# A change to a kernel

A Trainium2 kernel in raw Bass. Each change is traced through the code before it is run; then its result is given, and at the end why.

## The inputs

From the reference program:

~~~python
D_MODEL = 1024
BATCH = 1
SEQ = 256
DEPTH = 1
DEC_BATCH = 1
DEC_SEQ = 512
PAST_LEN = 128
GRID_W = 64
N_MEM = 256
ATT_HEADS = 8
ATT_KV_HEADS = 2
HEAD_DIM = 64
ATT_WIDTH = ATT_HEADS * HEAD_DIM
KV_WIDTH = ATT_KV_HEADS * HEAD_DIM
Q_BLOCK = 128
ROPE_THETA = 10000.0
ROPE_AXIS_DIM = HEAD_DIM // 2
CONV_WIDTH = D_MODEL - ATT_WIDTH
CONV_KSIZE = 31
MIX_WIDTH = ATT_WIDTH + CONV_WIDTH
IN_WIDTH = ATT_WIDTH + 2 * KV_WIDTH + 2 * CONV_WIDTH
MEM_HEADS = 4
MEM_HEAD_DIM = D_MODEL // MEM_HEADS
N_GROUPS = 4
EXPERTS_PER_GROUP = 8
N_EXPERTS = N_GROUPS * EXPERTS_PER_GROUP
TOP_K = 2
D_EXPERT = 256
LN_EPS = 1e-5
RMS_EPS = 1e-6
DEEPNORM_ALPHA = (2.0 * DEPTH) ** 0.25
DEEPNORM_BETA = (8.0 * DEPTH) ** -0.25
kernel_name = 'hybrid_bidir_encoder_gqa_conformer_hmoe'
~~~

The reference program's inputs, by name, type and shape:

~~~text
x_prompt: float32 [1, 256, 1024]
x_sample: float32 [1, 512, 1024]
mem_prompt: float32 [1, 256, 1024]
mem_sample: float32 [1, 256, 1024]
ln_in_g: float32 [1024]
ln_in_b: float32 [1024]
ln_mem_g: float32 [1024]
ln_mem_b: float32 [1024]
w_in: float32 [1, 1024, 1792]
q_norm_g: float32 [1, 64]
k_norm_g: float32 [1, 64]
conv_w: float32 [1, 31, 512]
conv_b: float32 [1, 512]
conv_ln_g: float32 [1, 512]
conv_ln_b: float32 [1, 512]
w_mix_out: float32 [1, 1024, 1024]
ln1_g: float32 [1, 1024]
ln1_b: float32 [1, 1024]
w_cq: float32 [1, 1024, 1024]
w_ck: float32 [1, 1024, 1024]
w_cv: float32 [1, 1024, 1024]
w_co: float32 [1, 1024, 1024]
ln2_g: float32 [1, 1024]
ln2_b: float32 [1, 1024]
w_router_g: float32 [1, 1024, 4]
b_router_g: float32 [1, 4]
w_router_e: float32 [1, 4, 1024, 8]
b_router_e: float32 [1, 4, 8]
w_e_gate: float32 [1, 32, 1024, 256]
w_e_up: float32 [1, 32, 1024, 256]
w_e_down: float32 [1, 32, 256, 1024]
ln3_g: float32 [1, 1024]
ln3_b: float32 [1, 1024]
~~~

## The kernel

This version passes the check below. Parts that the changes do not touch are left out, as marked.

~~~python
from contextlib import ExitStack
import concourse.bass as bass
from concourse import mybir
F32 = mybir.dt.float32
BF16 = mybir.dt.bfloat16
I32 = mybir.dt.int32
U32 = mybir.dt.uint32
ALU = mybir.AluOpType
ACT = mybir.ActivationFunctionType
AX = mybir.AxisListType
P = 128
D = 1024
KC = D // P
SEQS = ((0, 256), (256, 512))
T = sum(n for _, n in SEQS)
NT = T // P
# ... lines 17 to 45 left out
def weight_slabs(w_in, w_mix, w_ck, w_cv, w_cq, w_co):
    return [("a", w_in[:, 768:1280]), ("g", w_in[:, 1280:1792]), ("q", w_in[:, 0:512]), ("kv", w_in[:, 512:768]),
# ... lines 48 to 51 left out
            ("co0", w_co[:, 0:512]), ("co1", w_co[:, 512:1024])]
# ... lines 53 to 65 left out
            for i in range(length // P):
                out.append((n, s, h, i, N_MEM))
            n += 1
    return out
SELF, CROSS = self_units(), cross_units()
QKV_ORDER = [("q", 0), ("q", 1), ("kv", 0), ("kv", 1)] + [(what, i) for i in range(2, NT) for what in ("q", "kv")]
S_AHEAD = 3
STEPS = len(SELF) // 2
GQ = 2 * P
QKT_AT = {3: (2, 3), 6: (4, 5)}
CK_AT = {k: n for n, k in enumerate((0, 1, 2, 3, 4, 5, 6, 7, 8, 10, 11, 13, 14, 15, 16, 17))}
MIX_AT = {19 + n: n for n in range(8)}
# ... lines 78 to 84 stand in the diff
def expert_blocks():
    blocks = [("pair", n, n + 1) for n in range(0, FIXED, 2)]
    ranks, pos = [], FIXED
    nxt = {"B": 0, "M": RANK_CAP.index(128), "P": RANK_CAP.index(64)}
    for what in MIX:
        if what == "P":
            blocks.append(("pair", pos, pos + 1))
        else:
            blocks += [("one", pos, half) for half in range(2 if what == "B" else 1)]
        for _ in range(2 if what == "P" else 1):
            ranks.append(nxt[what])
            nxt[what] += 1
# ... lines 97 to 111 left out
def plan_banks():
    place, used, turn = {}, [0] * 8, {}
    def take(kind, key):
        banks = {"mm": (0, 1, 2, 3), "tr": (4, 5), "pv": (6, 7), "first": (4, 5, 6, 7)}[kind]
        b = banks[turn.get(kind, 0) % len(banks)]
        turn[kind] = turn.get(kind, 0) + 1
        place[key] = (b, used[b])
        used[b] += 1
    for i in range(NT):
        for j in range(2):
            take("first", ("hT", 0, i, j))
    for i in range(MT):
        for j in range(2):
            take("tr", ("mT", i, j))
    for c in range(CC):
        for s in range(2):
            take("mm", ("a", c, s))
            take("mm", ("g", c, s))
    for what, i in QKV_ORDER:
        take("mm", (what, i))
    turn["mm"] += turn["mm"] % 2
    for key in ("qT", "kT"):
        turn["tr"] += turn["tr"] % 2
    def qk(i):
        take("tr", ("qT", i))
        take("tr", ("kT", i))
    qk(0)
    qk(1)
    for k in range(STEPS + 3):
        if k < STEPS:
            take("mm", ("sS", 2 * k))
            take("mm", ("sS", 2 * k + 1))
        if 2 <= k < STEPS + 2:
            take("tr", ("sT", 2 * k - 4))
            take("tr", ("sT", 2 * k - 3))
        if k >= 4 and k % 2 == 0:
            take("pv", ("sO", (k - 4) // 2))
        for i in QKT_AT.get(k, ()):
            qk(i)
        if CK_AT.get(k, 1) % 2 == 0:
            take("pv", ("ck", CK_AT[k] // 2))
        if MIX_AT.get(k, 1) % 2 == 0:
            take("pv", ("mix", *divmod(MIX_AT[k] // 2, 2)))
        for what, at in (("mean", MEAN_AT), ("var", VAR_AT)):
            if k == at:
                take("mm", (what, 0))
                take("mm", (what, 1))
    for a, term in MIX_TERMS:
        take("mm", ("mx", a, term))
    for i in range(MT):
        for j in range(2):
            take("tr", ("hT", 1, i, j))
    for term in TERMS:
        for i in range(MT // 2):
            take("mm", ("cv", term, i))
    for i in range(MT, NT):
        for j in range(2):
            take("tr", ("hT", 1, i, j))
    for term in TERMS:
        for c in range(CQ_CHUNKS):
            take("mm", ("cq", term, c))
    for u in range(len(CROSS)):
        take("mm", ("xS", u))
        take("tr", ("xT", u))
    for n in range(CROSS[-1][0] + 1):
        for j in range(2):
            take("pv", ("xO", n, j))
# ... lines 179 to 187 stand in the diff
    take("pv", "route")
    for key in ("rank", "count", "counts", "order", "caps"):
        take("mm", key)
    take("tr", "firstD")
    for key in ("firstA", "firstB"):
        take("pv", key)
    for key in ("base", "list"):
        place[key] = (7, used[7])
        used[7] += 1
    return place, used
def encoder(nc, x, mem, w_slabs, lnp, ln_cols, rope_cos, rope_sin, q_gain, k_gain, cpar_dram, w_router, b_router,
            w_gate, w_up, w_down, y):
# ... lines 200 to 204 left out
    with ExitStack() as ctx:
# ... lines 206 to 217 left out
        memx = sb("memx", [P, 2 * D])
        hTv = hT[:, :].rearrange("p (k t) -> p k t", k=KC)
# ... lines 220 to 240 left out
        rtmp = [memx[:, 640 * n:640 * (n + 1)].rearrange("p (h d) -> p h d", h=NQK) for n in range(2)]
# ... lines 242 to 246 left out
        cstd = memx[:, 0:T]
# ... lines 248 to 250 left out
        mxS = {f"S{n + 1}": memx[:, 512 * n:512 * (n + 1)].rearrange("p (k t) -> p k t", k=4) for n in range(4)}
        def mx_rows(a):
            return [[catv[:, 4 * k:4 * k + 4, i * P:(i + 1) * P] for k in range(2)] for i in (2 * a + 3, 2 * a + 2)]
        cv_at = [(slab_names.index(f"cv{j}") % 3) for j in range(2)]
        cvB = [[ring[:, cv_at[j], 2048 * k:2048 * (k + 1)] for j in range(2)] for k in range(2)]
        cvT = {"T1": cvB[0][1], "T2": cat[:, 2048:4096], "T3": cat[:, 0:2048], "T4": cvB[1][0]}
        cvA = [[mT[k][:, :, N_MEM * h:N_MEM * (h + 1)] for k in range(2)] for h in range(2)]
        cvS = {name: a.rearrange("p (k t) -> p k t", k=4) for name, a in
               (("S1", cat[:, 4096:5120]), ("S2", cat[:, 5120:6144]), ("S3", memx[:, 0:1024]), ("S4", memx[:, 1024:2048]))}
        def cv_out(h, j, i):
            return vm[:, MT // 2 * h + i, 512 * j:512 * (j + 1)]
        co_at = [(slab_names.index(f"co{j}") % 3) for j in range(2)]
        coB = [[ring[:, co_at[j], 2048 * k:2048 * (k + 1)] for j in range(2)] for k in range(2)]
# ... lines 264 to 271 stand in the diff
        cqA = [[ring[:, cq_at[j], 2048 * k:2048 * (k + 1)] for k in range(2)] for j in range(2)]
        cqS = {"S1": ring[:, 3 - sum(cq_at), 0:2048], "S2": ring[:, 3 - sum(cq_at), 2048:4096],
               "S3": cqA[1][0], "S4": cqA[0][1]}
        cqB = [[hTv[:, 4 * k:4 * k + 4, TH * h:TH * (h + 1)] for h in range(2)] for k in range(2)]
        cqT = {"T1": cqB[0][1]}
        for name, a in (("T2", early[:, 4 * TH:8 * TH]), ("T3", early[:, 0:4 * TH]),
                        ("T4", scr[:, 2 * T:2 * T + 4 * TH])):
            cqT[name] = a.rearrange("p (k t) -> p k t", k=4)
        def cq_out(j, half, c):
            return catv[:, CQ_CHUNKS * j + c, TH * half:TH * (half + 1)]
        PTP = [hT[:, 2048 * n:2048 * (n + 1)].rearrange("p (h k t) -> p h k t", h=2, k=4) for n in range(2)]
        sprob = [hT[:, 4096 + 512 * n:4096 + 512 * (n + 1)] for n in range(4)]
        PT = [early[:, 2048 * n:2048 * (n + 1)].rearrange("p (k t) -> p k t", k=4) for n in range(2)]
        prob = [memx[:, 512 * n:512 * (n + 1)] for n in range(4)]
        mrow = [memx[:, D * n:D * (n + 1)] for n in range(2)]
# ... lines 287 to 293 left out
        act_g = [memx[:, 256 * n:256 * (n + 1)] for n in range(2)]
        hid = [memx[:, 512 + 256 * n:512 + 256 * (n + 1)] for n in range(2)]
        hidT = [memx[:, 1024 + 256 * n:1024 + 256 * (n + 1)].rearrange("p (k t) -> p k t", k=2) for n in range(2)]
# ... lines 297 to 302 left out
        before = sb("before", [P, P])
# ... lines 304 to 396 left out
        combined, cv_combined, co_combined = sem("combined"), sem("cv_combined"), sem("co_combined")
# ... lines 398 to 419 left out
        block = ctx.enter_context(nc.Block())
        def full(eng, key):
            b, n = place[key]
            eng.wait_ge(bank_full[b], n + 1)
            return ps[:, b, :]
        def was_read(eng, key):
            b, n = place[key]
            eng.wait_ge(bank_free[b], n + 1)
        def later(n):
            return not isinstance(n, int) or n >= 1
        def free(key):
            return bank_free[place[key][0]]
# ... lines 432 to 438 stand in the diff
            eng.wait_ge(slab_in[n % 3], 16 * sum(3 if slab_names[m] in ("mix0", "mix1") else 1
                                                 for m in range(n % 3, n + 1, 3)))
            return n % 3
        LN_X = list(range(NT))
        LN_M = [LN_X[-1] + 1 + i for i in range(MT)]
# ... lines 444 to 450 stand in the diff
        def gains(n):
            return hats(n) - len(FOLD)
        def dones(n):
            return n + 1 - len(FOLD)
        @block.sync
        def _(sp):
            def bcast(v):
                return v.rearrange("(a d) -> a d", a=1).to_broadcast([P, v.shape[0]])
            def load_gb(n):
                sp.dma_start(gb[:, 0, :], bcast(lnp[2 * n])).then_inc(gb_in, 16)
                sp.dma_start(gb[:, 1, :], bcast(lnp[2 * n + 1])).then_inc(gb_in, 16)
            def chunks(w, in_dram=False):
# ... lines 463 to 520 left out
            def load_d(b, e):
                sp.dma_start(wd[b], w_down[bass.ds(e, 1)].rearrange("e (p k) f -> p (e k f)", p=P)).then_inc(wd_in[b], 16)
            def expert(n):
                if n < FIXED:
                    return n
                c = 1 + 2 * LIST + RANK_AT[n - FIXED]
                return sp.value_load(ctl[0:1, c:c + 1], min_val=0, max_val=NE - 1)
            load_gu(0, 0)
            load_gu(2, 2)
            for i in range(NT):
                if i == 2:
                    full(sp, ("co7", CO_PAIRS - 1, TERMS[-1]))
                    load_d(0, 0)
# ... lines 534 to 540 stand in the diff
            full(sp, "route")
            load_d(3, 3)
            load_gu(4, 4)
            sp.wait_ge(scratch_done, 1)
            load_gu(5, 5)
            sp.wait_ge(order_ready, 1)
            for what, n in load_order():
                if what == "gu":
                    sp.wait_ge(gu_full, LAST_BLOCK[n - GU_SLOTS] + 1)
                    load_gu(n % GU_SLOTS, expert(n))
                else:
                    sp.wait_ge(down_full, LAST_BLOCK[n - D_SLOTS] + 1)
                    load_d(n % D_SLOTS, expert(n))
# ... lines 554 to 571 left out
            for i in range(NT):
                sp.wait_ge(ln_done, dones(LN_3[i]))
                sp.dma_start(y[i * P:(i + 1) * P, :], hres[:, i, :]).then_inc(y_out, 16)
            sp.wait_ge(y_out, 16 * NT)
        def ln_rows(n):
# ... lines 577 to 582 left out
            for ns in (LN_2, LN_3):
                if n in ns:
                    return hres[:, ns.index(n), :], gb[:, 0, :], gb[:, 1, :]
        def gb_wait(eng, n):
            if n in LN_1:
                eng.wait_ge(gb1_in, 32)
            else:
                eng.wait_ge(gb_in, 32 * (1 + [n in ns for ns in (LN_2, LN_3)].index(True)))
        def pool_coef(pool, n, link):
            pool.wait_ge(ln_stats, n + 1)
            if n - 2 in SHORT:
                pool.wait_ge(ln_done, dones(n - 2))
            elif n >= 2:
# ... lines 596 to 600 left out
        def pool_gain(pool, n):
            if n in SHORT or n in FOLD:
# ... lines 603 to 607 left out
        def act_hat(act, n):
            if n in SHORT:
                return
            rows, _, _ = ln_rows(n)
            act.wait_ge(ln_coef, n + 1)
            nc.scalar.activation(rows, rows, ACT.Identity, bias=lnc[:, n % 2, 1:2],
                                 scale=lnc[:, n % 2, 0:1]).then_inc(ln_hat, 1)
        def dve_stats(dve, n, link):
            rows, _, _ = ln_rows(n)
            if n >= 2:
                dve.wait_ge(ln_coef, n - 1)
            for j in range(2):
                last = nc.vector.bn_stats(stats[:, n % 2, j, :], rows[:, 512 * j:512 * (j + 1)])
            link(last)
            nc.vector.bn_aggr(mv[:, n % 2, :], stats[:, n % 2, :, :]).then_inc(ln_stats, 1)
            if n in SHORT:
                dve.wait_ge(ln_stats, n + 1)
        def dve_bias(dve, n, link):
            rows, g, b = ln_rows(n)
            gb_wait(dve, n)
            if n in SHORT:
                link(nc.vector.scalar_tensor_tensor(out=rows, in0=rows, scalar=mv[:, n % 2, 0:1], in1=g,
                                                    op0=ALU.subtract, op1=ALU.mult))
                dve.wait_ge(ln_coef, n + 1)
                nc.vector.scalar_tensor_tensor(out=rows, in0=rows, scalar=lnc[:, n % 2, 0:1], in1=b,
                                               op0=ALU.mult, op1=ALU.add).then_inc(ln_done, 1)
                return
            dve.wait_ge(ln_gain, gains(n))
            nc.vector.tensor_tensor(rows, rows, b, ALU.add).then_inc(ln_done, 1)
        @block.gpsimd
        def _(pool):
# ... lines 639 to 732 left out
            norms(LN_2, lag=0)
# ... lines 734 to 761 left out
            def scatter(j):
                if j >= 2:
                    pool.wait_ge(rows_out[j % 2], 16 * (j // 2))
                row_index(j, 1, sidx[j % 2], sidx_ready)
                pool.wait_ge(yo_a, j + 1)
                pool.wait_ge(yo_d, j + 1)
                rows_from(j % 2)
            def col(c):
                return tab[:, bass.ds(2 * c, 1)], tab[:, bass.ds(2 * c + 1, 1)]
            pool.wait_ge(route_dve, 5)
            for k in range(2):
                g.tensor_scalar(held[k][:, :, 0, :], pick[k].rearrange("p t g e -> p t (g e)"), ecol, None,
# ... lines 774 to 780 stand in the diff
            pool.wait_ge(order_ready, 1)
            for m in range(NSB):
                if m + 2 < NSB:
                    gather(m + 2)
                if m >= 1:
                    scatter(m - 1)
                if m == 2:
                    pool.wait_ge(table_init, 16)
                    for k in range(2):
                        pool.wait_ge(slots_ready, k + 1)
                        for i in range(NT):
                            g.indirect_dma_start(table_dram, bass.IndirectOffsetOnAxis(ap=slots[:, k, i:i + 1], axis=0),
# ... lines 793 to 821 left out
            norms(LN_3)
        @block.scalar
        def _(act):
# ... lines 825 to 829 left out
            def rows_T(layer, i):
                for j in range(2):
                    key = ("hT", layer, i, j)
                    bank = full(act, key)
                    dst = (catv if layer == 2 else hTv)[:, 4 * j:4 * j + 4, i * P:(i + 1) * P]
                    a.activation(dst, bank.rearrange("p (k t) -> p k t", k=4), ACT.Copy).then_inc(free(key), 1)
            def first_T(i):
# ... lines 837 to 839 left out
                for k in range(4):
                    last = a.activation(hTv[:, k, i * P:(i + 1) * P], bank[:, k * P:(k + 1) * P], ACT.Identity,
# ... lines 842 to 862 left out
            act_hat(act, LN_X[0])
            act_hat(act, LN_X[1])
            first_T(0)
            first_T(1)
            for n in LN_X[2:]:
                act_hat(act, n)
# ... lines 869 to 872 left out
            act_hat(act, LN_M[0])
            act_hat(act, LN_M[1])
# ... lines 875 to 880 left out
            act_hat(act, LN_M[2])
            act_hat(act, LN_M[3])
# ... lines 883 to 907 left out
            def exps(kind, units, u0):
                done = []
                def head_out(n):
                    s, h = next((s, h) for m, s, h, _, _ in units if m == n)
                    t0, length = SEQS[s]
                    for j in range(2):
                        key = ("xO", n, j)
                        bank = full(act, key)
                        a.activation(hTv[:, 2 * h + j, t0:t0 + length], bank[:, 0:length],
                                     ACT.Copy).then_inc(free(key), 1)
                for u, (n, s, h, i, width) in enumerate(units):
                    last = u - S_AHEAD - 2
                    if last >= 0 and units[last][0] != units[last + 1][0]:
                        head_out(units[last][0])
                        done.append(units[last][0])
# ... lines 923 to 929 left out
                for n in range(units[-1][0] + 1):
                    if n not in done:
# ... lines 932 to 994 left out
            act_hat(act, LN_1[0])
            act_hat(act, LN_1[1])
            mix_first(1)
            for i in (0, 2):
                rows_T(1, i)
                rows_T(1, i + 1)
                act_hat(act, LN_1[i + 2])
                act_hat(act, LN_1[i + 3])
            for i in range(MT // 2):
                bank = full(act, ("cv", "P1", i))
                a.activation(cv_out(0, 1, i), bank, ACT.Copy).then_inc(free(("cv", "P1", i)), 1)
            for i in range(MT, NT):
                rows_T(1, i)
            for c in range(CQ_CHUNKS):
                key = ("cq", "P1", c)
# ... lines 1010 to 1027 stand in the diff
                was_read(act, ("hT", 2, i, 1))
                a.activation(hres[:, i, :], hres[:, i, :], ACT.Copy, scale=ALPHA).then_inc(scaled, 1)
            act.wait_ge(route_dve, 1)
            a.activation(gex, gex, ACT.Exp).then_inc(route_exp, 1)
            act.wait_ge(route_dve, 2)
            a.activation(ev, ev, ACT.Exp).then_inc(route_exp, 1)
            def block_act_T(j, b):
                act.wait_ge(rowsT_full, j + 1)
                a.activation(xT[b][:, 0:4, :], ps[:, 4, :].rearrange("p (k t) -> p k t", k=4),
                             ACT.Copy).then_inc(rowsT_a, 1)
            def block_act(j, b):
                act.wait_ge(gu_full, j + 1)
                if not isinstance(j, int) or j >= 2:
# ... lines 1041 to 1063 left out
            for n in LN_3:
                act_hat(act, n)
        @block.vector
        def _(dve):
# ... lines 1068 to 1073 left out
            def x_stats(n):
                dve.wait_ge(x_in[n], 16)
                dve_stats(dve, n, link)
            def first_T(i):
# ... lines 1078 to 1080 left out
                for k in range(4):
                    last = v.tensor_scalar(hTv[:, 4 + k, i * P:(i + 1) * P], bank[:, k * P:(k + 1) * P],
# ... lines 1083 to 1093 left out
            def mem_rows(ns):
                for n in ns:
                    i = LN_M.index(n)
                    dve.wait_ge(mem_in[i % 2], 16 * (i // 2 + 1))
                    dve_stats(dve, n, link)
# ... lines 1099 to 1167 left out
            def co_weights(n):
                h = slice(1024 * (n % 2), 1024 * (n % 2) + 1024)
                slab_wait(dve, "co0")
                slab_wait(dve, "co1")
                if n < 2:
                    v.tensor_tensor(coT["T3"][:, h], coB[1][1][:, h], coB[0][1][:, h], ALU.subtract).then_inc(co_combined, 1)
                else:
                    dve.wait_ge(co_combined, 2)
                    v.tensor_tensor(coT["T2"][:, h], coT["T3"][:, h], coB[0][0][:, h], ALU.add).then_inc(co_combined, 1)
# ... lines 1177 to 1226 left out
            def residual(key, i, j):
                bank = full(dve, key)
                rows = hres[:, i, 512 * j:512 * (j + 1)]
                return v.scalar_tensor_tensor(out=rows, in0=rows, scalar=ALPHA, in1=bank, op0=ALU.mult, op1=ALU.add)
            for k in range(STEPS + 3):
# ... lines 1232 to 1241 left out
                if MIX_AT.get(k - 1, 0) % 2 == 1:
                    dve.wait_ge(resid_done, NT)
                    i, j = divmod(MIX_AT[k - 1] // 2, 2)
                    residual(("mix", i, j), i, j).then_inc(free(("mix", i, j)), 1)
# ... lines 1246 to 1264 left out
            residual(("mix", 1, 1), 1, 1).then_inc(free(("mix", 1, 1)), 1)
            def half_row(i, j):
                return hres[:, i, 512 * j:512 * (j + 1)]
            def with_residual(i, j, term_sum):
                return v.scalar_tensor_tensor(out=half_row(i, j), in0=half_row(i, j), scalar=ALPHA, in1=term_sum,
                                              op0=ALU.mult, op1=ALU.add)
            def mix_rows(a, n):
# ... lines 1272 to 1274 left out
                elif n == 2:
                    dve.wait_ge(mx_combined, 1 + 8 * a)
                    ins = v.tensor_tensor(mxS["S2"], mxS["S1"], A11, ALU.subtract)
                elif n == 3:
# ... lines 1279 to 1283 left out
            def mix_term(a, term):
# ... lines 1285 to 1289 left out
                if term == "P2":
# ... lines 1291 to 1293 left out
                elif term == "P6":
# ... lines 1295 to 1297 left out
                elif term == "P7":
# ... lines 1299 to 1302 left out
                elif term == "P4":
                    add(e, 0).then_inc(f, 1)
                elif term == "P5":
# ... lines 1306 to 1316 left out
            dve_stats(dve, LN_1[0], link)
            dve_stats(dve, LN_1[1], link)
# ... lines 1319 to 1327 left out
            mix_term(0, "P2")
            mix_term(1, "P2")
            dve.wait_ge(mx_combined, 4)
            v.tensor_tensor(mxT["T4"], mxB[1][0], mxT["T2"], ALU.subtract).then_inc(mx_combined, 1)
            mix_term(0, "P6")
            v.tensor_tensor(mxT["T1"], mxB[0][1], mxB[0][0], ALU.subtract).then_inc(mx_combined, 1)
            dve_bias(dve, LN_1[0], link)
            mix_term(0, "P7")
            dve_bias(dve, LN_1[1], link)
            mix_term(0, "P4")
            mix_term(0, "P5")
            for n in (1, 2, 3):
                mix_rows(1, n)
            dve_stats(dve, LN_1[2], link)
            mix_term(0, "P3")
            mix_rows(1, 4)
            dve_stats(dve, LN_1[3], link)
            mix_term(1, "P6")
            mix_term(1, "P7")
            dve_bias(dve, LN_1[2], link)
            mix_term(1, "P4")
            dve_bias(dve, LN_1[3], link)
            mix_term(1, "P5")
            dve_stats(dve, LN_1[4], link)
            mix_term(1, "P3")
            dve_stats(dve, LN_1[5], link)
# ... lines 1354 to 1361 left out
            dve_bias(dve, LN_1[-2], link)
            dve_bias(dve, LN_1[-1], link)
# ... lines 1364 to 1369 left out
            for i in range(MT // 2):
                was_read(dve, ("cv", "P1", i))
                cv_sum("P2", cv_out(0, 0, i), cv_out(0, 1, i), i).then_inc(free(("cv", "P2", i)), 1)
            v.tensor_tensor(cvT["T4"], cvB[1][0], cvT["T2"], ALU.subtract).then_inc(cv_combined, 1)
            for i in range(MT // 2):
                cv_sum("P6", cv_out(0, 1, i), cv_out(0, 1, i), i).then_inc(free(("cv", "P6", i)), 1)
            for i in range(MT // 2):
                was_read(dve, ("cv", "P6", i))
                cv_sum("P7", cv_out(1, 1, i), cv_out(0, 1, i), i).then_inc(free(("cv", "P7", i)), 1)
            for i in range(MT // 2):
                was_read(dve, ("cv", "P7", i))
                cv_sum("P4", cv_out(1, 0, i), cv_out(1, 1, i), i).then_inc(free(("cv", "P4", i)), 1)
            for i in range(MT // 2):
                was_read(dve, ("cv", "P4", i))
                cv_sum("P5", cv_out(1, 1, i), cv_out(1, 1, i), i)
                cv_sum("P5", cv_out(0, 1, i), cv_out(0, 1, i), i).then_inc(free(("cv", "P5", i)), 1)
            for i in range(MT // 2):
                was_read(dve, ("cv", "P5", i))
                cv_sum("P3", cv_out(0, 1, i), cv_out(0, 1, i), i).then_inc(free(("cv", "P3", i)), 1)
# ... lines 1389 to 1402 left out
            def cq_sum(term, out, other, c):
                return v.scalar_tensor_tensor(out=out, in0=full(dve, ("cq", term, c))[:, 0:TH], scalar=MHD ** -0.5,
                                              in1=other, op0=ALU.mult, op1=ALU.add)
            for c in range(CQ_CHUNKS):
                was_read(dve, ("cq", "P1", c))
                cq_sum("P2", cq_out(0, 0, c), cq_out(0, 1, c), c).then_inc(free(("cq", "P2", c)), 1)
            v.tensor_tensor(cqS["S4"], cqA[0][1], cqS["S2"], ALU.subtract).then_inc(combined, 1)
            for c in range(CQ_CHUNKS):
                cq_sum("P6", cq_out(0, 1, c), cq_out(0, 1, c), c).then_inc(free(("cq", "P6", c)), 1)
            for c in range(CQ_CHUNKS):
                was_read(dve, ("cq", "P6", c))
                cq_sum("P7", cq_out(1, 1, c), cq_out(0, 1, c), c).then_inc(free(("cq", "P7", c)), 1)
            for c in range(CQ_CHUNKS):
                was_read(dve, ("cq", "P7", c))
                cq_sum("P4", cq_out(1, 0, c), cq_out(1, 1, c), c).then_inc(free(("cq", "P4", c)), 1)
            for c in range(CQ_CHUNKS):
                was_read(dve, ("cq", "P4", c))
                cq_sum("P5", cq_out(1, 1, c), cq_out(1, 1, c), c)
                cq_sum("P5", cq_out(0, 1, c), cq_out(0, 1, c), c).then_inc(free(("cq", "P5", c)), 1)
            for c in range(CQ_CHUNKS):
                was_read(dve, ("cq", "P5", c))
                cq_sum("P3", cq_out(0, 1, c), cq_out(0, 1, c), c).then_inc(free(("cq", "P3", c)), 1)
            softmax("x", CROSS, STEPS)
            def row_sums(a, part):
                (A11, A12), (A21, A22) = co_rows(a)
                if part == 0:
                    v.tensor_tensor(coS["S1"], A21, A22, ALU.add).then_inc(co_combined, 1)
                    dve.wait_ge(co_combined, 5 + 6 * a)
                    v.tensor_tensor(coS["S2"], coS["S1"], A11, ALU.subtract).then_inc(co_combined, 1)
                    return
                v.tensor_tensor(coS["S3"], A11, A21, ALU.subtract).then_inc(co_combined, 1)
                dve.wait_ge(co_combined, 6 + 6 * a)
                v.tensor_tensor(coS["S4"], A12, coS["S2"], ALU.subtract).then_inc(co_combined, 1)
            def add_term(a, term, i, j):
                return v.tensor_tensor(half_row(i, j), half_row(i, j), full(dve, ("co7", a, term)), ALU.add)
            def term_sum(a, term):
                e, l = 2 * a, 2 * a + 1
                f = free(("co7", a, term))
                if term == "P2":
                    was_read(dve, ("co7", a, "P1"))
                    link(with_residual(l, 0, coU[a]))
                    add_term(a, term, l, 0).then_inc(f, 1)
                elif term == "P6":
                    v.tensor_tensor(coU[a], full(dve, ("co7", a, term)), coU[a], ALU.add).then_inc(f, 1)
                    was_read(dve, ("co7", a, term))
                    link(with_residual(l, 1, coU[a]))
                elif term == "P7":
                    v.tensor_tensor(coV[a], full(dve, ("co7", a, term)), coU[a], ALU.add).then_inc(f, 1)
                    was_read(dve, ("co7", a, term))
                    with_residual(e, 0, coV[a])
                    link(with_residual(e, 1, coV[a]))
                elif term == "P4":
                    add_term(a, term, e, 0).then_inc(f, 1)
                elif term == "P5":
                    add_term(a, term, e, 1)
                    add_term(a, term, l, 1).then_inc(f, 1)
                    was_read(dve, ("co7", a, term))
                else:
                    add_term(a, term, l, 1).then_inc(f, 1)
                    was_read(dve, ("co7", a, term))
            for j in range(2):
                was_read(dve, ("xO", CROSS[-1][0], j))
            row_sums(0, 0)
            row_sums(0, 1)
            v.tensor_tensor(coT["T4"], coB[1][0], coT["T2"], ALU.subtract).then_inc(co_combined, 1)
            v.tensor_tensor(coT["T1"], coB[0][1], coB[0][0], ALU.subtract).then_inc(co_combined, 1)
            for term in TERMS[1:6]:
                term_sum(0, term)
            dve_stats(dve, LN_2[0], link)
            term_sum(0, "P3")
            row_sums(1, 0)
            dve_stats(dve, LN_2[1], link)
            row_sums(1, 1)
            term_sum(1, "P2")
            dve_bias(dve, LN_2[0], link)
            term_sum(1, "P6")
            term_sum(1, "P7")
            dve_bias(dve, LN_2[1], link)
            term_sum(1, "P4")
# ... lines 1482 to 1497 stand in the diff
            v.tensor_tensor(lg, bank[:, 0:NT * NR].rearrange("p (t n) -> p t n", t=NT),
                            br.rearrange("p (a n) -> p a n", a=1).to_broadcast([P, NT, NR]),
                            ALU.add).then_inc(free("route"), 1)
            was_read(dve, "route")
            dve.wait_ge(route_const, 21)
            def over(a, n):
                return a.rearrange("p (t a) -> p t a", a=1).to_broadcast([P, NT, n])
            def along(a, n):
                return a.rearrange("p (a e) -> p a e", a=1).to_broadcast([P, NT, n])
            def first_max(vals, n, top, mask, tmp, out):
                link(v.tensor_reduce(top, vals, AX.X, ALU.max))
                link(v.tensor_tensor(mask, vals, over(top, n), ALU.is_equal))
# ... lines 1510 to 1646 left out
            for m in range(NSB):
# ... lines 1648 to 1656 left out
                elif m == 1:
                    late_weights()
                elif m == 2:
# ... lines 1660 to 1679 left out
            for k, n in enumerate(LN_3):
# ... lines 1681 to 1684 left out
                dve_stats(dve, n, link)
                if k >= 2:
                    dve_bias(dve, LN_3[k - 2], link)
            for n in LN_3[-2:]:
                dve_bias(dve, n, link)
        @block.tensor
        def _(pe):
# ... lines 1692 to 1697 left out
            def done(key, last):
                last.then_inc(bank_full[place[key][0]], 1)
            def slab(name):
                w = w_slabs[slab_names.index(name)][1].shape[1]
                return ring[:, slab_wait(pe, name), 0:KC * w].rearrange("p (k c) -> p k c", k=KC)
            def product(key, out_of, lhs, rhs):
                bank = claim(key)
                for k in range(KC):
                    last = t.matmul(out_of(bank), lhs(k), rhs(k), start=(k == 0), stop=(k == KC - 1))
                return last
            def rows_T(layer, i, rows, n):
                if n in FOLD:
                    pe.wait_ge(ln_hat, hats(n))
                else:
                    pe.wait_ge(ln_done, dones(n))
                for j in range(2):
                    key = ("mT", i, j) if layer == "m" else ("hT", layer, i, j)
                    bank = claim(key)
                    for c in range(4):
                        last = t.transpose(bank[:, c * P:(c + 1) * P], rows[:, (4 * j + c) * P:(4 * j + c + 1) * P],
                                           ident[:, :])
                    done(key, last)
            def gates(c, s):
                t0, length = SEQS[s]
                for name, w in (("a", wa), ("g", wg)):
                    last = product((name, c, s), lambda k: k[:, 0:length], lambda k: w[:, k, c * P:(c + 1) * P],
                                   lambda k: hTv[:, k, t0:t0 + length])
                    done((name, c, s), last)
            pe.wait_ge(const_ready, 1)
            for i in range(2):
                rows_T(0, i, hres[:, i, :], LN_X[i])
# ... lines 1729 to 1733 left out
            for i in range(2, NT):
                rows_T(0, i, hres[:, i, :], LN_X[i])
# ... lines 1736 to 1738 left out
            wa, wg = slab("a"), slab("g")
            gates(1, 0)
            gates(1, 1)
            for i in range(2):
                rows_T("m", i, mrow[i], LN_M[i])
# ... lines 1744 to 1747 left out
            for i in range(2, MT):
                rows_T("m", i, mrow[i % 2], LN_M[i])
            def qk_T(i):
# ... lines 1751 to 1754 left out
                done(("qT", i), last)
                bank = claim(("kT", i))
                last = t.transpose(bank[:, 0:P], raw[i][:, PAIRS * P:(PAIRS + 1) * P], ident[:, :])
                done(("kT", i), last)
            wq, wkv = slab("q"), slab("kv")
            for what, i in QKV_ORDER:
                w, n = {"q": (wq, 512), "kv": (wkv, 256)}[what]
                last = product((what, i), lambda k: k[:, 0:n], lambda k: hTv[:, k, i * P:(i + 1) * P],
                               lambda k: w[:, k, :])
                done((what, i), last)
            def attention(kind, units, u0):
                def scores(u):
                    n, s, h, i, width = units[u]
                    bank = claim((kind + "S", u))
                    if u == SEQS[0][1] // P * MHEADS:
                        for c in range(CQ_CHUNKS):
                            was_read(pe, ("cq", "P3", c))
# ... lines 1772 to 1775 left out
                    done((kind + "S", u), last)
                def turn(u):
# ... lines 1778 to 1782 left out
                    done((kind + "T", u), last)
                def values(n):
                    if n == 0:
                        for i in range(MT // 2):
                            was_read(pe, ("cv", "P3", i))
# ... lines 1788 to 1792 left out
                    for j in range(2):
# ... lines 1794 to 1801 left out
                        done(key, last)
# ... lines 1803 to 1816 left out
            def self_scores(k):
                for u in (2 * k, 2 * k + 1):
# ... lines 1819 to 1823 left out
                    done(("sS", u), last)
            def self_turn(k):
                for u in (2 * k, 2 * k + 1):
# ... lines 1827 to 1831 left out
                    done(("sT", u), last)
            def self_values(g):
# ... lines 1834 to 1843 left out
                done(("sO", g), last)
            def memory_keys(n):
                c, half = divmod(n, 2)
                bank = claim(("ck", c)) if half == 0 else ps[:, place[("ck", c)][0], :]
                w = slab(f"ck{c // 4}")
# ... lines 1849 to 1851 left out
                if half == 1:
                    done(("ck", c), last)
            def early_mix(n):
# ... lines 1855 to 1860 left out
                w = slab(f"mix{j}")
# ... lines 1862 to 1864 left out
                if half == 1:
                    done(key, last)
            def channel_mean(what):
                for s, (t0, length) in enumerate(SEQS):
# ... lines 1869 to 1878 left out
                    done((what, s), last)
# ... lines 1880 to 1905 left out
            wm = [slab("mix0"), slab("mix1")]
# ... lines 1907 to 1909 left out
            def mx_term(a, term, rows, w):
# ... lines 1911 to 1913 left out
                done(("mx", a, term), last)
            def h1_T(i):
                rows_T(1, i, hres[:, i, :], LN_1[i])
            for a in range(2):
                (A11, A12), _ = mx_rows(a)
                mx_term(a, "P1", A11, mxB[0][0])
                mx_term(a, "P2", A12, mxB[1][0])
            for a in range(2):
                (A11, A12), (A21, A22) = mx_rows(a)
                pe.wait_ge(mx_combined, (4, 10)[a])
                mx_term(a, "P6", mxS["S2"], mxT["T2"])
                pe.wait_ge(mx_combined, (5, 11)[a])
                mx_term(a, "P7", mxS["S3"], mxT["T3"])
                if a == 0:
                    pe.wait_ge(mx_combined, 7)
                mx_term(a, "P4", A22, mxT["T4"])
                if a == 0:
                    pe.wait_ge(mx_combined, 8)
                mx_term(a, "P5", mxS["S1"], mxT["T1"])
# ... lines 1933 to 1935 left out
                mx_term(a, "P3", mxS["S4"], mxB[1][1])
# ... lines 1937 to 1940 left out
            def cv_term(term, rows, w):
                wk = w.rearrange("p (k c) -> p k c", k=4)
                for i in range(MT // 2):
# ... lines 1944 to 1946 left out
                    done(("cv", term, i), last)
            slab_wait(pe, "cv0")
            cv_term("P1", cvA[0][0], cvB[0][0])
            cv_term("P2", cvA[0][1], cvB[1][0])
            pe.wait_ge(cv_combined, 4)
            cv_term("P6", cvS["S2"], cvT["T2"])
            pe.wait_ge(cv_combined, 5)
            cv_term("P7", cvS["S3"], cvT["T3"])
            pe.wait_ge(cv_combined, 8)
            cv_term("P4", cvA[1][1], cvT["T4"])
            cv_term("P5", cvS["S1"], cvT["T1"])
            slab_wait(pe, "cv1")
            cv_term("P3", cvS["S4"], cvB[1][1])
            for i in range(MT, NT):
                rows_T(1, i, hres[:, i, :], LN_1[i])
# ... lines 1962 to 1964 left out
            def cq_term(term, w, rows):
                wk = w.rearrange("p (k c) -> p k c", k=4)
                for c in range(CQ_CHUNKS):
                    bank = claim(("cq", term, c))
# ... lines 1969 to 1971 left out
                    done(("cq", term, c), last)
            cq_term("P1", cqA[0][0], cqB[0][0])
            cq_term("P2", cqA[0][1], cqB[1][0])
            pe.wait_ge(combined, 4)
            cq_term("P6", cqS["S2"], cqT["T2"])
            pe.wait_ge(combined, 5)
            cq_term("P7", cqS["S3"], cqT["T3"])
            pe.wait_ge(combined, 6)
            cq_term("P4", cqA[1][1], cqT["T4"])
            pe.wait_ge(combined, 7)
            cq_term("P5", cqS["S1"], cqT["T1"])
            pe.wait_ge(combined, 8)
            cq_term("P3", cqS["S4"], cqB[1][1])
            for term in ("P2", "P4"):
# ... lines 1986 to 1992 stand in the diff
                for j in range(2):
                    was_read(pe, ("hT", 2, i, j))
                for k in range(KC):
                    last = t.matmul(logits[:, i * NR:(i + 1) * NR], catv[:, k, i * P:(i + 1) * P], wr[:, k, :],
                                    start=(k == 0), stop=(k == KC - 1))
                return last
            pe.wait_ge(small_in, 32)
            logits = claim("route")
            def co_term(a, term, rows, w):
                bank, wk = claim(("co7", a, term)), w.rearrange("p (k c) -> p k c", k=4)
                for k in range(4):
                    last = t.matmul(bank, rows[:, k, :], wk[:, k, :], start=(k == 0), stop=(k == 3))
                done(("co7", a, term), last)
            def h2_T(i):
                rows_T(2, i, hres[:, i, :], LN_2[i])
            for a in range(CO_PAIRS):
                (A11, A12), (A21, A22) = co_rows(a)
                co_term(a, "P1", A11, coB[0][0])
                co_term(a, "P2", A12, coB[1][0])
                pe.wait_ge(co_combined, 6 + 6 * a)
                co_term(a, "P6", coS["S2"], coT["T2"])
                pe.wait_ge(co_combined, 7 + 6 * a)
                co_term(a, "P7", coS["S3"], coT["T3"])
# ... lines 2016 to 2037 stand in the diff
            route(4)
            h2_T(NT - 1)
            done("route", route(NT - 1))
            pe.wait_ge(route_dve, 4)
            bank = claim("rank")
            t.matmul(bank[:, 0:NT * NE], before_h[:, :], both.rearrange("p t e -> p (t e)"), start=True, stop=False)
            for i in range(NT - 1):
                m = NT - 1 - i
                last = t.matmul(bank[:, (i + 1) * NE:NT * NE].rearrange("p (t e) -> p t e", t=m), ones_h[:, :],
                                both[:, i:i + 1, :].to_broadcast([P, m, NE]), start=False, stop=(m == 1))
            done("rank", last)
            def first(m):
# ... lines 2050 to 2059 left out
                done(key, last)
# ... lines 2061 to 2063 left out
            done("count", last)
# ... lines 2065 to 2067 left out
            done("counts", last)
# ... lines 2069 to 2072 left out
            done("order", last)
# ... lines 2074 to 2076 left out
            done("caps", last)
            first(1)
            first(2)
            def late_base():
                pe.wait_ge(counts_in, 1)
                last = t.matmul(ps[0:NE, 7, 0:1], before[0:NE, 0:NE], blocksc[0:NE], start=True, stop=True)
                done("base", last)
            def late_list():
# ... lines 2085 to 2089 left out
                done("list", last)
# ... lines 2091 to 2145 left out
            for m in range(NSB):
# ... lines 2147 to 2155 left out
                elif m == 2:
# ... lines 2157 to 2225 left out
~~~

## The check

Each version is built for the chip and then run in the instruction-level simulator with its race detector on. The run must end, and the outputs must be finite and agree with the reference within bounds. A version can fail by a data race, a semaphore race, a deadlock, NaN or inf, wrong values, a read of memory that it has not written, or a refusal by the build. The simulator fills memory that was never written with NaN and refuses most reads of bytes that still belong to an earlier tile.

## Change 1, to the kernel above

~~~diff
--- before.py
+++ after.py
@@ -78,7 +78,7 @@
 MEAN_AT, VAR_AT = 9, 12
 TERMS = ("P1", "P2", "P6", "P7", "P4", "P5", "P3")
 CQ_CHUNKS = KC // 2
-CO_PAIRS = 2
+CO_PAIRS = 3
 MIX_TERMS = [(a, term) for a in range(2) for term in TERMS[:2]] + [(a, term) for a in range(2) for term in TERMS[2:]]
 CO_WEIGHTS_AT = {10: 0, 12: 1, 14: 2, 16: 3}
 TH = T // 2
@@ -179,9 +179,6 @@
     for a in range(CO_PAIRS):
         for term in TERMS:
             take("mm", ("co7", a, term))
-    for i in range(2 * CO_PAIRS, NT):
-        for j in range(2):
-            take("mm", ("co", i, j))
     for i in range(NT):
         for j in range(2):
             take("tr", ("hT", 2, i, j))
@@ -264,8 +261,8 @@
         co3 = 3 - sum(co_at)
         coT = {"T3": ring[:, co3, 0:2048], "T2": ring[:, co3, 2048:4096], "T4": early[:, 4096:6144], "T1": early[:, 6144:8192]}
         coS = {f"S{n + 1}": scr[:, 4096 + 512 * n:4608 + 512 * n].rearrange("p (k t) -> p k t", k=4) for n in range(4)}
-        coU = [memx[:, 1024 * a:1024 * a + 512] for a in range(CO_PAIRS)]
-        coV = [memx[:, 1024 * a + 512:1024 * a + 1024] for a in range(CO_PAIRS)]
+        coU = [memx[:, 1024 * (a % 2):1024 * (a % 2) + 512] for a in range(CO_PAIRS)]
+        coV = [memx[:, 1024 * (a % 2) + 512:1024 * (a % 2) + 1024] for a in range(CO_PAIRS)]
         def co_rows(a):
             return [[hTv[:, 4 * k:4 * k + 4, i * P:(i + 1) * P] for k in range(2)] for i in (2 * a + 1, 2 * a)]
         cq_at = [(slab_names.index(f"cq{j}") % 3) for j in range(2)]
@@ -432,7 +429,7 @@
         slab_last = {"a": ("a", CC - 1, 1), "g": ("g", CC - 1, 1), "q": ("q", NT - 1), "kv": ("kv", NT - 1)}
         for j in range(2):
             slab_last |= {f"mix{j}": (("mx", 0, "P5"), ("mx", 1, "P3"))[j], f"ck{j}": ("ck", 4 * j + 3), f"cv{j}": ("cv", "P4", MT // 2 - 1),
-                          f"cq{j}": ("cq", "P3", CQ_CHUNKS - 1), f"co{j}": ("co", NT - 1, j)}
+                          f"cq{j}": ("cq", "P3", CQ_CHUNKS - 1), f"co{j}": ("co7", CO_PAIRS - 1, "P3")}
         slab_last["cv1"] = ("cq", "P5", CQ_CHUNKS - 1)
         def slab_wait(eng, name):
             n = slab_names.index(name)
@@ -444,7 +441,7 @@
         LN_1 = [LN_M[-1] + 1 + i for i in range(NT)]
         LN_2 = [LN_1[-1] + 1 + i for i in range(NT)]
         LN_3 = [LN_2[-1] + 1 + i for i in range(NT)]
-        SHORT = (LN_2[-1], LN_3[-1])
+        SHORT = (LN_2[-2], LN_2[-1], LN_3[-1])
         FOLD = LN_X + LN_M
         def hats(n):
             return n + 1 - len([m for m in SHORT if m <= n])
@@ -534,7 +531,7 @@
                     load_gu(1, 1)
                 sp.wait_ge(ln_done, dones(LN_2[i]))
                 sp.dma_start(h2_dram[i * P:(i + 1) * P, :], hres[:, i, :]).then_inc(h2_stored, 16)
-            full(sp, ("co", NT - 1, 1))
+            full(sp, ("co7", CO_PAIRS - 1, "P3"))
             load_d(1, 1)
             load_gu(3, 3)
             load_d(2, 2)
@@ -774,7 +771,7 @@
                                 ALU.mult).then_inc(low_ready, 1)
             pool.wait_ge(h2_stored, 16 * NT)
             pool.wait_ge(tabs_done, 1)
-            full(pool, ("co", NT - 1, 1))
+            full(pool, ("co7", CO_PAIRS - 1, "P3"))
             gather(0)
             gather(1)
             pool.wait_ge(tabs_done, 3)
@@ -1010,18 +1007,21 @@
                 bank = full(act, key)
                 a.activation(cq_out(0, 1, c), bank[:, 0:TH], ACT.Copy, scale=MHD ** -0.5).then_inc(free(key), 1)
             exps("x", CROSS, STEPS)
-            for a2 in range(CO_PAIRS):
+            def first_term(a2):
                 bank = full(act, ("co7", a2, "P1"))
+                if a2 >= 2:
+                    act.wait_ge(co_combined, 6 * a2)
                 a.activation(coU[a2], bank, ACT.Copy).then_inc(free(("co7", a2, "P1")), 1)
+            first_term(0)
+            first_term(1)
             act_hat(act, LN_2[0])
             act_hat(act, LN_2[1])
             rows_T(2, 0)
             rows_T(2, 1)
+            first_term(2)
             act_hat(act, LN_2[2])
             act_hat(act, LN_2[3])
-            rows_T(2, 2)
-            act_hat(act, LN_2[4])
-            for i in range(3, NT):
+            for i in range(2, NT):
                 rows_T(2, i)
             act.wait_ge(h2_stored, 16 * NT)
             for i in range(NT):
@@ -1482,16 +1482,20 @@
             term_sum(1, "P5")
             dve_stats(dve, LN_2[2], link)
             term_sum(1, "P3")
+            row_sums(2, 0)
             dve_stats(dve, LN_2[3], link)
-            for k in range(2 * CO_PAIRS, NT):
-                for j in range(2):
-                    residual(("co", k, j), k, j).then_inc(free(("co", k, j)), 1)
-                    if k == 4:
-                        dve_bias(dve, LN_2[2 + j], link)
-                    was_read(dve, ("co", k, j))
-                dve_stats(dve, LN_2[k], link)
-                if k == 4:
-                    dve_bias(dve, LN_2[4], link)
+            row_sums(2, 1)
+            term_sum(2, "P2")
+            dve_bias(dve, LN_2[2], link)
+            term_sum(2, "P6")
+            term_sum(2, "P7")
+            dve_bias(dve, LN_2[3], link)
+            term_sum(2, "P4")
+            term_sum(2, "P5")
+            dve_stats(dve, LN_2[4], link)
+            term_sum(2, "P3")
+            dve_stats(dve, LN_2[5], link)
+            dve_bias(dve, LN_2[4], link)
             dve_bias(dve, LN_2[-1], link)
             dve.wait_ge(small_in, 32)
             bank = full(dve, "route")
@@ -1986,7 +1990,8 @@
                 for c in range(CQ_CHUNKS):
                     was_read(pe, ("cq", term, c))
             attention("x", CROSS, len(SELF))
-            wo = [slab("co0"), slab("co1")]
+            slab("co0")
+            slab("co1")
             for j in range(2):
                 was_read(pe, ("xO", CROSS[-1][0], j))
             def route(i):
@@ -2016,22 +2021,18 @@
                 if a == 0:
                     pe.wait_ge(co_combined, 9)
                 else:
-                    h2_T(0)
+                    h2_T(2 * a - 2)
                 co_term(a, "P4", A22, coT["T4"])
                 if a == 0:
                     pe.wait_ge(co_combined, 10)
+                elif a == 2:
+                    route(0)
+                    route(1)
                 co_term(a, "P5", coS["S1"], coT["T1"])
                 pe.wait_ge(co_combined, 8 + 6 * a)
                 co_term(a, "P3", coS["S4"], coB[1][1])
-            h2_T(1)
-            for i in range(2 * CO_PAIRS, NT):
-                for j in range(2):
-                    last = product(("co", i, j), lambda k: k, lambda k: hTv[:, k, i * P:(i + 1) * P],
-                                   lambda k: wo[j][:, k, :])
-                    done(("co", i, j), last)
-                    if j == 0:
-                        route(i - 4)
-                h2_T(i - 2)
+                if a >= 1:
+                    h2_T(2 * a - 1)
             route(2)
             h2_T(NT - 2)
             route(3)
~~~

### Trace

1. Hunks in order:
 - `CO_PAIRS` goes from 2 to 3.
 - `plan_banks` drops the ("co", i, j) keys, so "co7" takes 21 "mm" turns.
 - `coU`/`coV` alias pair 2 onto pair 0's bytes in `memx`.
 - `slab_last` for co0/co1 names ("co7", 2, "P3").
 - `SHORT` gains `LN_2[-2]`.
 - SP and Pool wait on ("co7", 2, "P3") instead of ("co", 5, 1).
 - ACT gets `first_term(a2)` with a `co_combined` wait for pair 2, and `act_hat(LN_2[4])` goes.
 - DVE runs `row_sums(2, ..)` and `term_sum(2, ..)` in place of the ("co", ..) residuals.
 - PE drops `wo`, runs a third pair, and moves `h2_T` and `route`.

2. Row indices. NT = 768/128 = 6. `co_rows(2)` takes `i in (2 * a + 1, 2 * a)`, that is tiles 5 and 4. The last column is 6*128 = 768 = T, so the view is in bounds. The three pairs cover rows 1,0, then 3,2, then 5,4, so the removed ("co", 4..5, j) products are replaced.

3. `memx` holds 2*D = 2048 columns. coU[2] is 0:512 and coV[2] is 512:1024, equal to coU[0] and coV[0]. Could ACT overwrite coU[0] while DVE still reads it? `first_term(2)` waits for `co_combined` >= `6 * a2` = 12, so the increments have to be counted.

4. `co_combined`, from the printed lines:
 - `co_weights(n)` for n = 0..3 (`CO_WEIGHTS_AT` has four entries) adds one each: 4.
 - `row_sums(0, 0)`: S1 gives 5, then `wait_ge(co_combined, 5 + 6 * a)` waits for 5; S2 gives 6.
 - `row_sums(0, 1)`: S3 gives 7, the wait is for 6, S4 gives 8.
 - T4 gives 9 and T1 gives 10. PE's waits for 9 before P4 and 10 before P5 of pair 0 agree.
 - `row_sums(1, 0)`: S1 gives 11, the wait is for 5+6 = 11; S2 gives 12.
 - `row_sums(1, 1)`: S3 gives 13, the wait is for 12, S4 gives 14. PE's waits for pair 1 are 12, 13 and 14, and all agree.
 The value 12 therefore means that S2 of pair 1 has been formed. That follows all of `term_sum(0, ..)` on DVE, a strict FIFO queue. The S2 subtraction itself waits for S1, and the pair 0 reads of coU[0] stand earlier still. The alias closes against the reads of pair 0.

5. Pair 2 in the same count. Pair 0 added six (four row sums plus T4 and T1), but pair 1 added only four. After pair 1 the value is 14. DVE now issues, after `term_sum(1, "P3")`:
 `row_sums(2, 0)`: `v.tensor_tensor(coS["S1"], A21, A22, ALU.add).then_inc(co_combined, 1)` gives 15.
 The next line is `dve.wait_ge(co_combined, 5 + 6 * a)`, which with a = 2 waits for 17.
 Who could supply 16 and 17? The next increments are S2 of pair 2, directly behind this wait in the same DVE stream, and S3 and S4 in `row_sums(2, 1)`, later in that stream. T4 and T1 are formed once, before `TERMS[1:6]` of pair 0, and the diff adds no further increments of them.

6. Could a left-out line on another engine raise the semaphore by two? The waits for 5, 11, 12, 13 and 14 equal the printed totals exactly, and the waits of pairs 0 and 1 use those values to mark named operands. The diff adds no increment of `co_combined` outside `row_sums`. Nothing printed supplies the missing two.

7. PE shows the same mismatch. For a = 2 it waits for `6 + 6 * a` = 18 before P6, `7 + 6 * a` = 19 before P7, and `8 + 6 * a` = 20 before P3. Even if DVE got through, the total would end at 14 + 4 = 18. P6 would then pass only once S4 exists, and P7 would wait for 19 without end. Two independent waits are unreachable.

8. Does execution reach DVE's wait, or does an earlier fault come first? In pair 1 PE needs `h2_T(2 * a - 2)` = `h2_T(0)` before P4. Its `ln_done` comes from `dve_bias(LN_2[0])`, issued after `term_sum(1, "P2")`, so P4 is reachable. After P3 of pair 1, `h2_T(1)` needs `dve_bias(LN_2[1])`, issued before `term_sum(1, "P4")`; also reachable. `term_sum(1, "P3")` waits only for the P3 bank, which PE fills before `h2_T(1)`. DVE then reaches `row_sums(2, 0)`.

9. Overwriting `coS["S1"]` at that point: PE's P5 of pair 1, its last reader, was issued before P3. The Trainium skill's tensor engine page says that matmuls complete in program order, and DVE has waited for the P3 bank. No race arises there.

10. ACT's `first_term(2)`: coU[0] is written after `rows_T(2, 1)`, with `co_combined` already at 12 or more, and the bank filled by P1 of pair 2. P1 and P2 of pair 2 need only the `ring` weights and hT. Both can finish, and PE then stops at its wait for 18. DVE reads coU[2] only in `term_sum(2, "P2")`, which it never reaches.

11. `SHORT` with `LN_2[-2]`. With LN_2 = 16..21, tiles 20 and 21 use slots 0 and 1 of `mv` and `lnc`. `pool_coef(22)` sees `n - 2 in SHORT` and waits for `dones(20)`, and `pool_coef(23)` for `dones(21)`. `hats` and `gains` both subtract over SHORT, and `act_hat` returns early for tile 20. These counts stay consistent.

12. SP stops too: at i == 2 it waits for `("co7", CO_PAIRS - 1, TERMS[-1])`, the P3 of pair 2, which never comes. Pool's `gather` wait and ACT's `h2_stored` wait of 16*NT hang behind it. No other engine can release DVE.

13. The finding that decides is step 5: DVE waits for 17 while the count stands at 15, and the only later increments stand behind that wait. It holds on every schedule. No race or stale read was found before that point. The forecast is a hang in `row_sums(2, 0)`, with PE's wait for 18 stuck beside it.

Verdict before the run: it deadlocks (chance of passing: 3 in 100).

### Result

The version deadlocked.

~~~text
DeadlockException: Deadlock detected!
simulate(): machine quiescent with 21 timeline(s) still parked — deadlock:
  core 0 I-122: parked on SemWait { wait: SyncWait { sync_type: semaphore, id: 100, ant_name: Some("bank_full0"), wait_mode: sem_ge_imm, wait_value: Some(46), wait_reg: None }, receive_overhead_ns: 0 }
  core 0 I-1469: parked on SemWait { wait: SyncWait { sync_type: semaphore, id: 136, ant_name: Some("ln_stats"), wait_mode: sem_ge_imm, wait_value: Some(20), wait_reg: None }, receive_overhead_ns: 8 }
  core 0 I-3473: parked on SemWait { wait: SyncWait { sync_type: semaphore, id: 137, ant_name: Some("ln_coef"), wait_mode: sem_ge_imm, wait_value: Some(20), wait_reg: None }, receive_overhead_ns: 8 }
  core 0 I-5076: parked on SemWait { wait: SyncWait { sync_type: semaphore, id: 152, ant_name: Some("co_combined"), wait_mode: sem_ge_imm, wait_value: Some(17), wait_reg: None }, receive_overhead_ns: 7 }
[cut]
~~~

## Trying a fix

Steps 4, 5 and 7 found it: DVE is parked on `co_combined` at 17, with 15 reached. Pair 1 adds only four, so pair 2's sums count 15 to 18. Its waits need 15 and 16 on DVE, and 16, 17 and 18 on PE.

~~~diff
--- before.py
+++ after.py
@@ -1428,9 +1428,9 @@
                 if part == 0:
                     v.tensor_tensor(coS["S1"], A21, A22, ALU.add).then_inc(co_combined, 1)
-                    dve.wait_ge(co_combined, 5 + 6 * a)
+                    dve.wait_ge(co_combined, (5, 11, 15)[a])
                     v.tensor_tensor(coS["S2"], coS["S1"], A11, ALU.subtract).then_inc(co_combined, 1)
                     return
                 v.tensor_tensor(coS["S3"], A11, A21, ALU.subtract).then_inc(co_combined, 1)
-                dve.wait_ge(co_combined, 6 + 6 * a)
+                dve.wait_ge(co_combined, (6, 12, 16)[a])
                 v.tensor_tensor(coS["S4"], A12, coS["S2"], ALU.subtract).then_inc(co_combined, 1)
             def add_term(a, term, i, j):
@@ -2015,7 +2015,7 @@
                 co_term(a, "P1", A11, coB[0][0])
                 co_term(a, "P2", A12, coB[1][0])
-                pe.wait_ge(co_combined, 6 + 6 * a)
+                pe.wait_ge(co_combined, (6, 12, 16)[a])
                 co_term(a, "P6", coS["S2"], coT["T2"])
-                pe.wait_ge(co_combined, 7 + 6 * a)
+                pe.wait_ge(co_combined, (7, 13, 17)[a])
                 co_term(a, "P7", coS["S3"], coT["T3"])
                 if a == 0:
@@ -2030,5 +2030,5 @@
                     route(1)
                 co_term(a, "P5", coS["S1"], coT["T1"])
-                pe.wait_ge(co_combined, 8 + 6 * a)
+                pe.wait_ge(co_combined, (8, 14, 18)[a])
                 co_term(a, "P3", coS["S4"], coB[1][1])
                 if a >= 1:
~~~

Each wait now names the increment of the sum it needs, and pairs 0 and 1 keep their values. ACT's wait for 12 already marks S2 of pair 1, which follows DVE's pair 0 reads of `coU[0]`. The remaining risk is what the hang hid: the shortened norm of `LN_2[-2]`, left-out users of `memx`, or a left-out count in `pool_coef`. The printed orders of PE, ACT and DVE in pair 2 show no cycle. Chance of passing: 86 in 100.

The patched version passed the check.

The run confirms the recounted waits, and that nothing the hang hid, the shortened norm of `LN_2[-2]` and the `memx` aliasing included, fails this check; the patched version was not run on a chip. The patch cures the fault: each wait stands at its own operand's increment. It gives up no part of the change. The tuples hold three pairs only, and no hunk was tested alone. The forecast's risks in left-out lines were guesses.

## Why change 1 failed

The rule comes from the code: an engine parked on a semaphore cannot issue the increment that stands behind that wait, and here S2, S3 and S4 of pair 2 all follow it in the same DVE stream. `CO_PAIRS = 2` protected the old formula: pair 0 starts from 4 and pair 1 from 10, and `4 + 6 * a` gives both.

A chip would hang too (not run): the Trainium skill's page on debugging hangs names unsatisfiable semaphore waits as a cause.

The trace in hindsight. The forecast of a hang was right, and step 5 decided it.

Step 10 is false at "DVE reads coU[2] only in `term_sum(2, "P2")`": the P6 and P7 branches read `coU[a]` as well, equally unreached. Its claim on P1 and P2 also rests on `claim`, which is left out. Step 8 is false at "waits only for the P3 bank": `was_read(dve, ("co7", a, term))` follows, met by that term's own increment. Step 12 is imprecise: the printed parks at `ln_stats` 20 and `ln_coef` 20 likely lie before the `gather` and `h2_stored` waits it names.

Step 7 is incomplete: its total of 18 holds only if DVE gets through all its waits, and `row_sums(2, 1)` holds a further one, `6 + 6 * a` = 18, before S4. Past the wait for 17 alone the count would stop at 17, and PE's waits for 18, 19 and 20 would all be out of reach. The patched version lowers every one of these waits for pair 2. The first result settles step 6: no unseen line supplied the missing two.

To carry over. When a loop with semaphore targets of the form base plus stride times index gains a trip, recount the increments of every trip: a first trip with extra one-time increments can fit the stride for two trips and break it at the third.
